# A change to a kernel

A Trainium2 kernel in raw Bass. Each change is traced through the code before it is run; then its result is given, and at the end why.

## The inputs

From the reference program:

~~~python
D_MODEL = 1024
BATCH = 1
SEQ = 1024
DEPTH = 2
CHUNK = 64
Q_BLOCK = 128
HEAD_DIM = 64
EPS = 1e-5
NEG = -1e30
A_HEADS = 4
A_V_DIM = 2 * HEAD_DIM
B_HEADS = 4
B_KV_HEADS = 2
B_GROUP = B_HEADS // B_KV_HEADS
B_WINDOW = 128
B_WIN_CHUNKS = B_WINDOW // CHUNK
C_HEADS = 4
N_ALIBI = A_HEADS + B_HEADS
D_MIX = A_HEADS * A_V_DIM + B_HEADS * HEAD_DIM + C_HEADS * HEAD_DIM
D_FF = 4 * D_MODEL
SPLIT_SIZES = (
    A_HEADS * 2 * HEAD_DIM,
    A_HEADS * 2 * HEAD_DIM,
    A_HEADS * A_V_DIM,
    B_HEADS * HEAD_DIM,
    B_KV_HEADS * HEAD_DIM,
    B_KV_HEADS * HEAD_DIM,
    C_HEADS * HEAD_DIM,
    C_HEADS * HEAD_DIM,
    C_HEADS * HEAD_DIM,
    C_HEADS,
)
D_IN = sum(SPLIT_SIZES)
kernel_name = "hybrid_diff_swa_sink_fox_block"
_drawn_inputs = setup_inputs
def setup_inputs(seed: int = 0) -> dict:
    key = jax.random.key(seed)
    ks = jax.random.split(key, 13)
    nrm = jax.random.normal
    f32 = jnp.float32
    x = nrm(ks[0], (BATCH, SEQ, D_MODEL), f32)
    w_in = nrm(ks[1], (DEPTH, D_MODEL, D_IN), f32) * D_MODEL ** -0.5
    a_lambda = 0.1 * nrm(ks[2], (DEPTH, 4, HEAD_DIM), f32)
    a_subln = 1.0 + 0.02 * nrm(ks[3], (DEPTH, A_V_DIM), f32)
    b_sinks = 0.5 * nrm(ks[4], (DEPTH, B_HEADS), f32)
    c_fbias = 3.0 + 0.5 * nrm(ks[5], (DEPTH, C_HEADS), f32)
    w_out = nrm(ks[6], (DEPTH, D_MIX, D_MODEL), f32) * D_MIX ** -0.5
    g_mix = 1.0 + 0.02 * nrm(ks[7], (DEPTH, D_MODEL), f32)
    g_mlp = 1.0 + 0.02 * nrm(ks[8], (DEPTH, D_MODEL), f32)
    w_up = nrm(ks[9], (DEPTH, D_MODEL, D_FF), f32) * D_MODEL ** -0.5
    w_down = nrm(ks[10], (DEPTH, D_FF, D_MODEL), f32) * D_FF ** -0.5
    g_final = 1.0 + 0.02 * nrm(ks[11], (D_MODEL,), f32)
    return {"x": x, "w_in": w_in, "a_lambda": a_lambda, "a_subln": a_subln, "b_sinks": b_sinks,
            "c_fbias": c_fbias, "w_out": w_out, "g_mix": g_mix, "g_mlp": g_mlp,
            "w_up": w_up, "w_down": w_down, "g_final": g_final}
def setup_inputs(seed=0):
    import zlib
    import numpy as np
    out = dict(_drawn_inputs(seed))
    spreads = {}
    factors = {'a_subln': 4.618, 'b_sinks': 37.517, 'g_final': 23.147, 'c_fbias': 22.976, 'g_mlp': 4.792}
    for name, (base, spread) in spreads.items():
        noise = np.random.default_rng([zlib.crc32(name.encode()), seed]).standard_normal(out[name].shape)
        drawn = base * np.exp(spread * noise) if base else spread * noise
        out[name] = __import__('jax').numpy.asarray(drawn.astype(out[name].dtype))
    for name, factor in factors.items():
        out[name] = (out[name] * factor).astype(out[name].dtype)
    return out
~~~

## The kernel

This version passes the check below. Parts that the changes do not touch are left out, as marked.

~~~python
import math
from contextlib import ExitStack
import numpy as np
import concourse.bass as bass
from concourse import mybir
F32 = mybir.dt.float32
F32R = mybir.dt.float32r
ALU = mybir.AluOpType
ACT = mybir.ActivationFunctionType
AX = mybir.AxisListType
P = 128
BANK = 512
KB = 1024
class Half:
    def __init__(self, index, step, units, slab=None, side=0):
        self.index, self.step, self.units, self.slab, self.side = index, step, units, slab, side
        self.blocks = sum(n for _, _, n in units)
        self.last = False
        self.used = None
        self.frees = 0
class Slot:
    def __init__(self, step, first, half):
        self.step, self.first, self.half = step, first, half
        self.values = None
        self.pieces, self.ends, self.ended, self.split = [], None, None, []
        self.turns_v = None
        self.summed = None
        self.unfold = None
        self.stored = None
        self.exps = []
        self.second = False
def hybrid_encoder(nc, x, w_in, a_lambda, a_subln, b_sinks, c_fbias, w_out, g_mix, g_mlp,
                   w_up, w_down, g_final, out):
    _, S, D = x.shape
    DEPTH = w_in.shape[0]
    HD = a_lambda.shape[2]
    AH, BH, CH = 4, b_sinks.shape[1], c_fbias.shape[1]
    F = w_up.shape[2]
    CHUNK = 64
    EPS = 1e-5
    NEG = -1e30
    NC = D // P
    NQ = S // P
    GROUPS = F // D
    assert (S, D, HD, F) == (1024, 1024, 64, 4096) and NC == 8 and NQ == 8 and DEPTH == 2
    OFF_AK = AH * 2 * HD
    OFF_AV = 2 * OFF_AK
    OFF_BQ = OFF_AV + AH * 2 * HD
    OFF_BK = OFF_BQ + BH * HD
    OFF_BV = OFF_BK + BH * HD // 2
    OFF_CQ = OFF_BV + BH * HD // 2
    OFF_CK = OFF_CQ + CH * HD
    OFF_CV = OFF_CK + CH * HD
    OFF_CF = OFF_CV + CH * HD
    D_IN = OFF_CF + CH
    assert D_IN == w_in.shape[2]
    F_ROW = P - CH
    ORDER = [("B", 0), ("B", 1), ("C", 0), ("C", 1), ("A", 0), ("A", 1), ("A", 2), ("A", 3)]
    PAIRS = len(ORDER)
    FIRST_A = 4
    SLOPE_A = [2.0 ** (-8.0 * (2 * h + 1) / (AH + BH)) for h in range(AH)]
    SLOPE_B = [2.0 ** (-8.0 * (2 * h + 2) / (AH + BH)) for h in range(BH)]
    SLOPES = [(SLOPE_B[n], SLOPE_B[2 + n]) if g == "B" else (1.0, 1.0) if g == "C" else (SLOPE_A[n],) * 2
              for g, n in ORDER]
    Q, K, V_ = 0, 1, 2
    SLABS = [None, (0, Q), (0, K), (0, V_), (1, Q), (2, K), (2, Q), (2, V_)]
    for p in range(3, PAIRS):
        SLABS += [(p, Q), (p, K), (p, V_)]
    IN = len(SLABS)
    OUT = IN
    EXTRA = IN + 4
    LATE = 6
    NPARTIAL = 4
    OFIN = [4, 5, 0, 1, 6, 2, 7, 3]
    FINAL_OUT_PS = [0, 1, 3, 0, 1, 3, 0, 1]
    NPLAIN = 2
    NP = (F // P - NPLAIN) // 2
    NFFN = NPLAIN + GROUPS * NC
    LOADS = IN + 9 + NFFN
    DONE = IN + 8 + NFFN
    EVACS = IN + NPARTIAL + 8 + NFFN
    FFN_LOAD, FFN_DONE, FFN_EVAC = IN + 9, IN + 8, IN + NPARTIAL + 8
    NSPLIT = IN - 1
    NTURNS = sum(1 for s in SLABS if s and s[1] == V_)
    def slab_of(p, kind):
        return SLABS.index((0 if ORDER[p][0] == "B" and kind != Q else p, kind))
    def q_slot(p):
        return p % 2
    def kv_slot(p):
        return 0 if ORDER[p][0] == "B" else (p + 1) % 2
    def chunk_of(slab):
        return (slab + NC // 2) % NC
    NT = PAIRS * NQ
    def window(t):
        p, i = t // NQ, t % NQ
        blocks = min(i + 1, 2) if ORDER[p][0] == "B" else i + 1
        return i + 1 - blocks, blocks
    def phases(t):
        return 1 if window(t)[1] <= 4 else 2
    PHASE0 = [sum(phases(u) for u in range(t)) for t in range(NT + 1)]
    NPHASE = PHASE0[NT]
    PIECES = {0: [2] * 8, 1: [3, 3, 2, 3, 3, 2, 0, 4], 2: [2, 2, 3, 3, 2, 4, 4, 4], 3: [4, 3, 3, 2, 2, 3, 3, 4],
              4: [4, 3, 3, 2, 3, 3, 2, 4], 5: [4, 3, 3, 2, 3, 3, 2, 4], 6: [4, 3, 3, 2, 3, 3, 2, 3],
              7: [3, 3, 3, 2, 2, 2, 3, 3]}
    MIX_AT = {53: [0, 1], 54: [2, 3], 55: [4, 5], 61: [6]}
    SCALE_AT = {FIRST_A * NQ + 2 * NQ + 3: (0, 2), FIRST_A * NQ + 3 * NQ + 2: (2, 3)}
    halves, slots = [], []
    def add_half(step, units, slab=None, side=0):
        halves.append(Half(len(halves), step, units, slab, side))
        return halves[-1]
# ... lines 111 to 134 left out
    MIX_LAST = [add_half(None, [(0, 4 * side, 4)], NC - 1, side) for side in range(2)]
    NHALF = len(halves)
# ... lines 137 to 147 left out
    NUSED = used
# ... lines 149 to 169 left out
    def folds(t):
        return ORDER[t // NQ][0] == "C"
    def load_of(done):
        return done if done < EXTRA else done + 1
# ... lines 174 to 208 left out
    def load_done(n):
        return n if n < EXTRA else n - 1
    FINAL_PS = (0, 1, 3)
    H = S // 2
    PROD = 7
    P1, P5, P6, P2, P7, P3, P4 = range(PROD)
    T1, T2, T3, T4 = range(4)
    C11, C22, C12, C21 = range(4)
    DOWN_PS = 0 if NP % 2 else 2
    U_ORDER = [4, 5, 6, 7, 0, 1, 2, 3]
    x_rows = x[0].rearrange("(b p) d -> p b d", p=P)
    out_rows = out[0].rearrange("(b p) d -> p b d", p=P)
    x_saved = nc.dram_tensor("x_saved", (P, NC, S), F32, kind="Internal").ap()
    cum_saved = nc.dram_tensor("cum_saved", (DEPTH, CH * S), F32, kind="Internal").ap()
    u_saved = nc.dram_tensor("u_saved", (F // P, P, S), F32, kind="Internal").ap()
    with ExitStack() as ctx:
        def sem(name):
            return ctx.enter_context(nc.semaphore(name))
        base = (nc.sbuf_base + 31) // 32 * 32
        def place(name, shape, offset, dtype=F32):
            return nc.alloc_sbuf_tensor_at(name, shape, dtype, offset=base + offset)
        W_AT, REGION_AT, PT_AT = 0, (20 * KB, 84 * KB), 148 * KB
        RMS_AT, TMP_AT, GATE_AT, X_AT, T_AT = 156 * KB, 160 * KB, 164 * KB, 168 * KB, 200 * KB
# ... lines 232 to 279 left out
        def small(name, shape, dtype=F32):
            t = place(name, shape, cursor[0], dtype)
            cursor[0] += (4 * int(np.prod(shape[1:])) + 31) // 32 * 32
            assert base + cursor[0] <= nc.sbuf_usable_end
            return t
# ... lines 285 to 291 left out
        NPAR = (2 * DEPTH + 1) * NC
# ... lines 293 to 317 left out
        ps = [ctx.enter_context(nc.psum_tensor(f"ps{i}", [P, 2 * BANK], F32)) for i in range(4)]
# ... lines 319 to 321 left out
        slab_done = sem("slab_done")
# ... lines 323 to 371 left out
        setup_pe = sem("setup_pe")
        par_loaded = sem("par_loaded")
        bc_loaded = sem("bc_loaded")
        out_done = sem("out_done")
        t_scaled = sem("t_scaled")
        t_made = sem("t_made")
        t_hi_done = sem("t_hi_done")
        t_split = sem("t_split")
        a_loaded = [sem(f"a_loaded{i}") for i in range(2)]
        a_summed = sem("a_summed")
        a_hi_done = sem("a_hi_done")
        a_split = sem("a_split")
        product = sem("product")
        c_copied = sem("c_copied")
        c_read = sem("c_read")
        c_added = sem("c_added")
        u_squared = sem("u_squared")
        ring_stored = [sem(f"ring_stored{i}") for i in range(2)]
        c_stored = [sem(f"c_stored{b}") for b in range(4)]
        u_loaded = [sem(f"u_loaded{i}") for i in range(4)]
        u_hi_done = sem("u_hi_done")
        block = ctx.enter_context(nc.Block())
        def w_dram(matrix, l):
            return matrix[l].rearrange("(c p) n -> p c n", p=P)
        def w_slot(l, done):
            return (DONE * l + done) % 2
        def bank_of(l, half):
            return (NHALF * l + half.index) % 2
        def pair_bank(n, which):
            if n % 2 == 0:
                return ps[2][:, 0:BANK] if which == "Z" else ps[3][:, 0:BANK] if which == "X" else ps[3][:, BANK:2 * BANK]
            return ps[1][:, 0:BANK] if which == "Z" else ps[0][:, 0:BANK] if which == "X" else ps[0][:, BANK:2 * BANK]
        def products(l, n, i):
            return PROD * (NP * l + n) + i + 1
        def free_slot(engine, l, n, i):
            if n:
                engine.wait_ge(product, products(l, n - 1, i))
            elif i == P6:
                engine.wait_ge(ring_stored[0], 16 * (NPLAIN // 2) * (l + 1))
            elif i == P7:
                engine.wait_ge(ring_stored[1], 16 * (NPLAIN // 2) * (l + 1))
            elif i in (P1, P2):
                engine.wait_ge(slab_done, DONE * l + FFN_DONE + NPLAIN - 1)
            elif i in (P3, P4):
                engine.wait_ge(slab_done, DONE * l + FFN_DONE + NPLAIN)
        def a_source(l, i):
            first, second = slice(0, P), slice(P, 2 * P)
            return {P1: a_raw[:, 0, :, first], P2: a_raw[:, 1, :, first], P4: a_raw[:, 1, :, second],
                    P5: s_sum[l][0][:], P6: s_sum[l][1][:], P7: s_sum[l][2][:], P3: s_sum[l][3][:]}[i]
        def at_slab(half):
            return slice(half.side * BANK, (half.side + 1) * BANK)
        @block.sync
        def _(sp):
# ... lines 425 to 434 left out
            def load(l, n, parts):
                if LOADS * l or not isinstance(n, int) or n:
                    sp.wait_ge(w_split, LOADS * l + n)
                for dst, src in parts:
                    sp.dma_start(dst, src).then_inc(w_loaded, 16)
            def halves_of(src):
                h = NC // 2
                return [(w_raw[:, h:NC], src[:, h:NC]), (w_raw[:, 0:h], src[:, 0:h])]
            for l in range(DEPTH):
                win = w_dram(w_in, l)
                def load_proj(s):
                    if s == 0:
                        return load(l, s, halves_of(win[:, :, D_IN - P:D_IN]))
                    p, kind = SLABS[s]
                    grp, n = ORDER[p]
                    if grp == "B" and kind == Q:
                        at = OFF_BQ + HD * n
                        return load(l, s, [(w_raw[:, :, g * HD:(g + 1) * HD],
                                            win[:, :, at + 2 * HD * g:at + 2 * HD * g + HD]) for g in range(2)])
                    c0 = {"A": (0, OFF_AK, OFF_AV), "B": (OFF_BQ, OFF_BK, OFF_BV), "C": (OFF_CQ, OFF_CK, OFF_CV)}[grp][kind]
                    c0 += 0 if grp == "B" else P * n
                    load(l, s, halves_of(win[:, :, c0:c0 + P]))
# ... lines 457 to 466 left out
                def load_out(k):
                    load(l, OUT + k if k < 4 else OUT + k + 1, halves_of(wo[:, :, k * P:(k + 1) * P]))
                def restore(c):
                    sp.wait_ge(turned, NHALF * l + mix_ready[c])
                    sp.dma_start(xt[:, c], x_saved[:, c]).then_inc(x_back[c], 16)
# ... lines 472 to 488 left out
                def load_a(n, h):
                    if n == 0:
                        sp.wait_ge(ss_done, 2 * l + 1)
                        sp.wait_ge(last_done, NPARTIAL * (l + 1))
                        if l:
                            sp.wait_ge(a_split, products(l - 1, NP - 1, P4))
                    else:
                        sp.wait_ge(a_split, products(l, n - 1, P6 if h == 0 else P4))
                    at = (NPLAIN + 2 * n) * P
                    sp.dma_start(a_raw[:, h], up_pair[h, :, :, at:at + 2 * P]).then_inc(a_loaded[h], 16)
                def store_ring(m):
                    sp.wait_ge(u_squared, (NPLAIN + 4 * NP) * l + m + 1)
                    sp.dma_start(u_saved[m], ring[m % 2][:]).then_inc(ring_stored[m % 2], 16)
                def store_block(n, b):
                    sp.wait_ge(u_squared, (NPLAIN + 4 * NP) * l + NPLAIN + 4 * n + b + 1)
                    m, side = NPLAIN + 2 * n + (b in (C21, C22)), H * (b in (C12, C22))
                    sp.dma_start(u_saved[m, :, side:side + H], c_block[l][b][:]).then_inc(c_stored[b], 16)
                def load_u(g, q):
# ... lines 507 to 509 left out
                    elif g == 0 and q < 4:
                        sp.wait_ge(product, products(l, NP - 1, P6 if q == 2 else P7))
                    else:
                        sp.wait_ge(u_split, count - 3)
# ... lines 514 to 519 left out
                def load_down(k):
                    load(l, FFN_LOAD + NPLAIN + k, halves_of(down[k // NC, k % NC]))
# ... lines 522 to 542 left out
                load_u(0, 2)
                sp.wait_ge(product, products(l, NP - 1, P5))
                load_down(0)
                store_block(NP - 1, C11)
# ... lines 547 to 583 left out
            def norm_squares(n):
                for k in range(NC):
                    pool.wait_ge(squared, NC * n + k + 1)
                    if k == 0:
                        if n:
                            pool.wait_ge(ss_done, n)
                        nc.gpsimd.tensor_tensor(sq_sum[:], ring[0][:], ones[:, 0:1].to_broadcast([P, S]),
                                                ALU.mult).then_inc(sq_added, 1)
                    else:
                        pool.wait_ge(sq_added, NC * n + k)
                        nc.gpsimd.tensor_tensor(sq_sum[:], sq_sum[:], ring[k % 2][:], ALU.add).then_inc(sq_added, 1)
            for l in range(DEPTH):
                def low_weights(n):
                    pool.wait_ge(w_hi_done, LOADS * l + n + 1)
                    j = w_slot(l, load_done(n))
                    for c in range(0, NC, 2):
                        low = nc.gpsimd.tensor_tensor(w_lo[:, j, c:c + 2], w_raw[:, c:c + 2], w_hi[:, j, c:c + 2].bitcast(F32),
                                                      ALU.subtract)
                    low.then_inc(w_split, 1)
                def scale_head(n):
                    pool.wait_ge(o_inv_done, 3 * l + (1 if n < 2 else 2))
                    for b in range(0, NQ, 2):
                        o = o_out[:, FIRST_A + n, b * P:(b + 2) * P].rearrange("p (b e) -> p b e", e=P)
                        scaled = nc.gpsimd.tensor_tensor(o, o, o_inv[:, n * NQ + b:n * NQ + b + 2].unsqueeze(2)
                                                         .to_broadcast([P, 2, P]), ALU.mult)
                    scaled.then_inc(o_scaled, 1)
# ... lines 610 to 626 left out
        def _(act):
            A = nc.scalar
            def split_load(l, n):
                act.wait_ge(w_loaded, 32 * LOADS * l + 32 * n + 32)
                if n == EXTRA:
                    A.activation(xw_hi[:].rearrange("p i k n -> p (i k) n"), w_raw[:, 0:2 * NPARTIAL],
                                 ACT.Copy).then_inc(w_hi_done, 1)
                    return
                d = load_done(n)
                if DONE * l + d > 1:
                    act.wait_ge(slab_done, DONE * l + d - 1)
                A.activation(w_hi[:, w_slot(l, d)], w_raw[:], ACT.Copy).then_inc(w_hi_done, 1)
            def prepare(n, k, c, h_hi, gain, square=True):
                A.activation(h_hi[:, c], xt[:, c], ACT.Copy,
                             scale=param[:, bass.ds(gain, 1)]).then_inc(h_hi_done, 1)
                if square:
                    if NC * n + k >= 2:
                        act.wait_ge(sq_added, NC * n + k - 1)
                    A.activation(ring[k % 2][:], xt[:, c], ACT.Square).then_inc(squared, 1)
            def spill(c):
                act.dma_start(x_saved[:, c], xt[:, c]).then_inc(x_spilled, 16)
            def root_mean_square(n):
                act.wait_ge(ss_done, n + 1)
                A.activation(rms_col[:], ps[2][:, 0:NQ], ACT.Sqrt, bias=eps[:, 0:1], scale=1.0 / D).then_inc(rms_done, 1)
            def rms_to_rows(n):
                act.wait_ge(rms_spread, n + 1)
                A.activation(inv_rms[:], ps[2][:], ACT.Copy).then_inc(rms_out, 1)
# ... lines 654 to 656 left out
            def first_squares(b):
                if b == 0:
                    for i in range(4):
                        act.wait_ge(x_loaded[i], 16)
                A.activation(first_sq[:, b], first_rows[:, b], ACT.Square, accum_out=row_sq[:, b:b + 1])
# ... lines 662 to 672 left out
            for l in range(DEPTH):
# ... lines 674 to 756 left out
                def rms_of_heads(n0, n1):
                    act.wait_ge(o_var, 3 * l + (1 if n0 == 0 else n0))
                    A.activation(o_inv[:, n0 * NQ:n1 * NQ], o_inv[:, n0 * NQ:n1 * NQ], ACT.Sqrt).then_inc(o_rms, 1)
# ... lines 760 to 789 left out
                def scale_t(c):
                    A.activation(t_raw[l][:, T3, c], xt[:, c, H:S], ACT.Copy,
                                 scale=param[:, 2 * NC * l + NC + c:2 * NC * l + NC + c + 1]).then_inc(t_scaled, 1)
                def t_high(i):
                    act.wait_ge(t_made, 8 * l + 4 + (T1, T3, T2, T4).index(i) + 1)
                    A.activation(t_hi[l][:, i], t_raw[l][:, i], ACT.Copy).then_inc(t_hi_done, 1)
                def square_ring(m):
                    act.wait_ge(evacuated, EVACS * l + FFN_EVAC + m + 1)
                    A.activation(ring[m % 2][:], ring[m % 2][:], ACT.Square).then_inc(u_squared, 1)
                def square_block(n, b):
                    act.wait_ge(c_added, 4 * (NP * l + n) + b + 1)
                    A.activation(c_block[l][b][:], c_block[l][b][:], ACT.Square).then_inc(u_squared, 1)
                def copy_out(n, i):
                    b, bank, sign = {P1: (C11, "X", 1.0), P5: (C22, "Z", -1.0), P6: (C12, "X", 1.0)}[i]
                    act.wait_ge(product, products(l, n, i))
                    if NP * l + n:
                        act.wait_ge(c_stored[b], 16 * (NP * l + n))
                    if n == 0:
                        act.wait_ge(slab_done, DONE * l + FFN_DONE + NPLAIN)
                    A.activation(c_block[l][b][:], pair_bank(n, bank), ACT.Copy, scale=sign).then_inc(c_copied, 1)
                def a_high(n, i):
                    free_slot(act, l, n, i)
                    if i in (P1, P2, P4):
                        act.wait_ge(a_loaded[0 if i == P1 else 1], 16 * (NP * l + n + 1))
                    else:
                        act.wait_ge(a_summed, 4 * (NP * l + n) + (P5, P6, P7, P3).index(i) + 1)
                    A.activation(a_hi[l][i][:], a_source(l, i), ACT.Copy).then_inc(a_hi_done, 1)
                def down_high(k):
                    act.wait_ge(w_loaded, 32 * (LOADS * l + FFN_LOAD + NPLAIN + k + 1))
                    if k < 2:
                        act.wait_ge(product, products(l, NP - 1, P2 if k == 0 else P4))
                    else:
                        act.wait_ge(slab_done, DONE * l + FFN_DONE + NPLAIN + k - 1)
                    A.activation(w_hi[:, w_slot(l, FFN_DONE + NPLAIN + k)], w_raw[:], ACT.Copy).then_inc(w_hi_done, 1)
                def u_high(g, q):
                    c = U_ORDER[q]
                    act.wait_ge(u_loaded[q % 4], 16 * ((GROUPS * NC * l + NC * g + q) // 4 + 1))
                    if g == 0:
                        act.wait_ge(product, products(l, NP - 1, P3 if c >= NC // 2 else P4))
                        if c < NC // 2:
                            for b in range(4):
                                act.wait_ge(c_stored[b], 16 * NP * (l + 1))
                    else:
                        act.wait_ge(slab_done, DONE * l + FFN_DONE + NPLAIN + NC * (g - 1))
                    A.activation(wide_hi[(l + 1 + g) % 2][:, c], stage[q % 4][:], ACT.Copy).then_inc(u_hi_done, 1)
                for c in range(NC // 2):
                    scale_t(c)
                root_mean_square(2 * l)
                t_high(T1)
                rms_to_rows(2 * l + 1)
                a_high(0, P1)
                t_high(T2)
                square_ring(0)
                t_high(T3)
                a_high(0, P5)
                a_high(0, P6)
                square_ring(1)
                a_high(0, P2)
                t_high(T4)
                copy_out(0, P1)
                copy_out(0, P5)
                a_high(0, P7)
                a_high(0, P3)
                a_high(0, P4)
                for n in range(NP - 1):
                    if n:
                        copy_out(n, P1)
                    a_high(n + 1, P1)
                    if n:
                        copy_out(n, P5)
                    copy_out(n, P6)
                    a_high(n + 1, P5)
                    a_high(n + 1, P6)
                    square_block(n, C11)
                    a_high(n + 1, P2)
                    a_high(n + 1, P7)
                    square_block(n, C22)
                    a_high(n + 1, P3)
                    square_block(n, C12)
                    a_high(n + 1, P4)
                    square_block(n, C21)
                copy_out(NP - 1, P1)
                copy_out(NP - 1, P5)
                copy_out(NP - 1, P6)
                square_block(NP - 1, C11)
                down_high(0)
# ... lines 876 to 915 left out
        def _(dve):
            V = nc.vector
# ... lines 918 to 939 left out
            def split_load(l, n):
                dve.wait_ge(w_hi_done, LOADS * l + n + 1)
                j = w_slot(l, load_done(n))
                V.tensor_tensor(w_lo[:, j], w_raw[:], w_hi[:, j].bitcast(F32), ALU.subtract).then_inc(w_split, 1)
            def h_low(count, hi, lo, c, gain):
                dve.wait_ge(h_hi_done, count)
                V.scalar_tensor_tensor(out=lo[:, c], in0=xt[:, c], scalar=param[:, gain:gain + 1],
                                       in1=hi[:, c].bitcast(F32), op0=ALU.mult, op1=ALU.subtract).then_inc(h_split, 1)
            def invert_rms(n):
                dve.wait_ge(rms_done, n + 1)
                V.reciprocal(rms_col[:], rms_col[:]).then_inc(rms_inverted, 1)
# ... lines 951 to 975 left out
            for l in range(DEPTH):
# ... lines 977 to 979 left out
                def evacuate(s):
                    dve.wait_ge(slab_done, DONE * l + s + 1)
                    if s > 1:
                        dve.wait_ge(split_done, NSPLIT * l + s - 1)
                    p, kind = SLABS[s]
                    src = ps[s % 2 if s < 4 else 1]
                    if kind == Q:
                        e = V.scalar_tensor_tensor(out=part[:], in0=src[:], scalar=q_scale[:, p:p + 1], in1=inv_rms[:],
                                                   op0=ALU.mult, op1=ALU.mult)
                    else:
                        e = V.tensor_tensor(part[:], src[:], inv_rms[:], ALU.mult)
                    e.then_inc(evacuated, 1)
# ... lines 992 to 1006 left out
                dve.wait_ge(rms_out, 2 * l + 1)
                dve.wait_ge(slab_done, DONE * l + 1)
                V.tensor_tensor(cum[96:P], ps[0][96:P], inv_rms[96:P], ALU.mult).then_inc(evacuated, 1)
                evacuate(1)
# ... lines 1011 to 1023 left out
                def lambdas():
                    dve.wait_ge(setup_act, 1)
                    for n in range(DEPTH):
                        lam_init = 0.8 - 0.6 * math.exp(-0.3 * n)
                        V.tensor_tensor(neg_lam[:, n:n + 1], lam_dot[:, 2 * n + 1:2 * n + 2], lam_dot[:, 2 * n:2 * n + 1],
                                        ALU.subtract)
                        V.drain()
                        V.tensor_scalar(neg_lam[:, n:n + 1], neg_lam[:, n:n + 1], -lam_init, None, ALU.add)
                    V.drain()
# ... lines 1033 to 1084 left out
                def invert_sums(t):
                    c = (2 * t) % 8
                    dve.wait_ge(exp_done, 2 * NT * l + 2 * t + 2)
                    if ORDER[t // NQ][0] == "B":
                        V.tensor_tensor(row_sum[:, c:c + 2], row_sum[:, c:c + 2], sink_exp[:, c:c + 2], ALU.add)
                        V.drain()
                    V.reciprocal(inv_sum[:, c:c + 2], row_sum[:, c:c + 2]).then_inc(inv_ready, 1)
# ... lines 1092 to 1104 left out
                def fold_values(t):
                    dve.wait_ge(pt_used, NUSED * l + max(h.used + 1 for h in halves if h.step == t))
                    at = BANK * (t % 2)
                    V.tensor_reduce(fold[:], ps[3][:, at:at + 4 * P].rearrange("p (m h q) -> p m q h", m=2, h=2), AX.X,
                                    ALU.add).then_inc(folded, 1)
# ... lines 1110 to 1127 left out
                def variances(n0, n1):
                    dve.wait_ge(o_squared, NQ * AH * l + NQ * n1)
                    h = slice(n0 * NQ, n1 * NQ)
                    V.scalar_tensor_tensor(out=o_inv[:, h], in0=a_sum[:, h], scalar=EPS, in1=a_sum[:, h],
                                           op0=ALU.mult, op1=ALU.mult)
                    V.drain()
                    V.scalar_tensor_tensor(out=o_inv[:, h], in0=o_sq[:, h], scalar=1.0 / P, in1=o_inv[:, h],
                                           op0=ALU.mult, op1=ALU.add).then_inc(o_var, 1)
                def invert_heads(n0, n1):
                    dve.wait_ge(o_rms, 3 * l + (1 if n0 == 0 else n0))
                    V.reciprocal(o_inv[:, n0 * NQ:n1 * NQ], o_inv[:, n0 * NQ:n1 * NQ]).then_inc(o_inv_done, 1)
                def add_out(k):
                    dve.wait_ge(x_back[k], 16 * (l + 1))
                    dve.wait_ge(slab_done, DONE * l + OUT + k + 1)
                    V.tensor_tensor(xt[:, k], ps[1][:], xt[:, k], ALU.add).then_inc(evacuated, 1)
                dve.wait_ge(x_spilled, 16 * NC * (l + 1))
# ... lines 1144 to 1191 left out
                for f, c in enumerate(OFIN):
# ... lines 1193 to 1196 left out
                    else:
                        dve.wait_ge(slab_done, DONE * l + OUT + c + 1)
                    V.tensor_tensor(xt[:, c], ps[FINAL_OUT_PS[f]][:], xt[:, c], ALU.add).then_inc(evacuated, 1)
                    h_low(2 * NC * l + NC + f + 1, h_hi, h_lo, c, 2 * NC * l + NC + c)
# ... lines 1201 to 1205 left out
                def make_t(k):
# ... lines 1207 to 1212 left out
                    t.then_inc(t_made, 1)
                    V.drain()
                    for c in pair:
                        t = V.scalar_tensor_tensor(out=raw[:, T3, c], in0=xt[:, c + 4, H:S], scalar=gain[:, c + 4:c + 5],
                                                   in1=raw[:, T3, c], op0=ALU.mult, op1=ALU.subtract)
                    t.then_inc(t_made, 1)
                    for c in pair:
                        t = V.scalar_tensor_tensor(out=raw[:, T2, c], in0=xt[:, c + 4, H:S], scalar=gain[:, c + 4:c + 5],
                                                   in1=raw[:, T1, c], op0=ALU.mult, op1=ALU.add)
                    t.then_inc(t_made, 1)
                    V.drain()
                    for c in pair:
                        t = V.scalar_tensor_tensor(out=raw[:, T4, c], in0=xt[:, c + 4, 0:H], scalar=gain[:, c + 4:c + 5],
                                                   in1=raw[:, T2, c], op0=ALU.mult, op1=ALU.subtract)
                    t.then_inc(t_made, 1)
                def t_low(i):
                    dve.wait_ge(t_hi_done, 4 * l + i + 1)
                    V.tensor_tensor(t_lo[l][:, i], t_raw[l][:, i], t_hi[l][:, i].bitcast(F32), ALU.subtract).then_inc(t_split, 1)
                def hidden(m):
                    dve.wait_ge(slab_done, DONE * l + FFN_DONE + m + 1)
                    if m >= 2:
                        dve.wait_ge(ring_stored[m % 2], 16 * ((NPLAIN * l + m) // 2))
                    V.scalar_tensor_tensor(out=ring[m % 2][:], in0=ps[m % 2][:], scalar=0.0, in1=inv_rms[:], op0=ALU.max,
                                           op1=ALU.mult).then_inc(evacuated, 1)
                def sum_a(n, k):
                    a11, a12 = a_raw[:, 0, :, 0:P], a_raw[:, 1, :, 0:P]
                    a21, a22 = a_raw[:, 0, :, P:2 * P], a_raw[:, 1, :, P:2 * P]
                    s1, s2, s3, s4 = [t[:] for t in s_sum[l]]
                    out, x, y, op = [(s1, a21, a22, ALU.add), (s2, s1, a11, ALU.subtract), (s3, a11, a21, ALU.subtract),
                                     (s4, s2, a12, ALU.subtract)][k]
                    if k == 0:
                        for h in range(2):
                            dve.wait_ge(a_loaded[h], 16 * (NP * l + n + 1))
                        if n == 0:
                            dve.wait_ge(slab_done, DONE * l + FFN_DONE + NPLAIN)
                    V.tensor_tensor(out, x, y, op).then_inc(a_summed, 1)
                def a_low(n, i):
                    dve.wait_ge(a_hi_done, products(l, n, i))
                    V.tensor_tensor(a_lo[l][i][:], a_source(l, i), a_hi[l][i][:].bitcast(F32),
                                    ALU.subtract).then_inc(a_split, 1)
                def add_block(n, b):
                    i, bank, copies, op = {C11: (P2, "Y", 1, ALU.add), C22: (P7, "X", 2, ALU.add), C12: (P3, "Z", 3, ALU.subtract)}[b]
                    dve.wait_ge(c_copied, 3 * (NP * l + n) + copies)
                    dve.wait_ge(product, products(l, n, i))
                    V.tensor_tensor(c_block[l][b][:], c_block[l][b][:], pair_bank(n, bank), op).then_inc(c_read, 1)
                def rectify(n, b):
                    rms = inv_rms[:, H * (b in (C12, C22)):H * (b in (C12, C22)) + H]
                    src = c_block[l][b][:]
                    if b == C21:
                        dve.wait_ge(product, products(l, n, P4))
                        if NP * l + n:
                            dve.wait_ge(c_stored[b], 16 * (NP * l + n))
                        src = pair_bank(n, "X")
                    V.scalar_tensor_tensor(out=c_block[l][b][:], in0=src, scalar=0.0, in1=rms, op0=ALU.max,
                                           op1=ALU.mult).then_inc(c_added, 1)
                def down_low(k):
                    dve.wait_ge(w_hi_done, LOADS * l + FFN_LOAD + NPLAIN + k + 1)
                    z = w_slot(l, FFN_DONE + NPLAIN + k)
                    V.tensor_tensor(w_lo[:, z], w_raw[:], w_hi[:, z].bitcast(F32), ALU.subtract).then_inc(w_split, 1)
                def u_low(g, q):
                    c, r = U_ORDER[q], (l + 1 + g) % 2
                    dve.wait_ge(u_hi_done, GROUPS * NC * l + NC * g + q + 1)
                    V.tensor_tensor(wide_lo[r][:, c], stage[q % 4][:], wide_hi[r][:, c].bitcast(F32),
                                    ALU.subtract).then_inc(u_split, 1)
                def add_down(k):
                    dve.wait_ge(slab_done, DONE * l + FFN_DONE + NPLAIN + k + 1)
                    c = k % NC
                    V.tensor_tensor(xt[:, c], ps[DOWN_PS + k % 2][:], xt[:, c], ALU.add).then_inc(evacuated, 1)
                make_t(0)
                invert_rms(2 * l + 1)
                make_t(1)
                V.drain()
                dve.wait_ge(rms_out, 2 * l + 2)
                hidden(0)
                t_low(T1)
                a_low(0, P1)
                t_low(T2)
                sum_a(0, 0)
                V.drain()
                sum_a(0, 1)
                a_low(0, P5)
                hidden(1)
                sum_a(0, 2)
                V.drain()
                sum_a(0, 3)
                a_low(0, P6)
                a_low(0, P2)
                t_low(T3)
                a_low(0, P7)
                a_low(0, P3)
                t_low(T4)
                a_low(0, P4)
                for n in range(NP):
                    ahead = n + 1 < NP
                    if ahead:
                        a_low(n + 1, P1)
                        sum_a(n + 1, 0)
                        V.drain()
                        sum_a(n + 1, 1)
                        a_low(n + 1, P5)
                    add_block(n, C11)
                    if ahead:
                        sum_a(n + 1, 2)
                    V.drain()
                    if ahead:
                        sum_a(n + 1, 3)
                    rectify(n, C11)
                    if ahead:
                        a_low(n + 1, P6)
                        a_low(n + 1, P2)
                    add_block(n, C22)
                    V.drain()
                    rectify(n, C22)
                    if ahead:
                        a_low(n + 1, P7)
                    else:
                        down_low(0)
                    add_block(n, C12)
                    V.drain()
                    rectify(n, C12)
                    if ahead:
                        a_low(n + 1, P3)
                    else:
                        u_low(0, 0)
                    rectify(n, C21)
                    if ahead:
                        a_low(n + 1, P4)
                for q in range(1, 7):
                    u_low(0, q)
# ... lines 1342 to 1354 left out
            invert_rms(2 * DEPTH)
            V.drain()
            for c in range(NC):
                dve.wait_ge(y_turned, c + 1)
# ... lines 1359 to 1361 left out
        def _(pe):
            T = nc.tensor
            def turn(src, dst, count, done):
                for b in range(count):
                    tr = T.transpose(dst[:, b * P:(b + 1) * P], src[:, b * P:(b + 1) * P], ident)
                tr.then_inc(done, 1)
            def sum_squares(n):
                pe.wait_ge(sq_added, NC * n + NC)
                for b in range(NQ):
                    mm = T.matmul(ps[2][:, b:b + 1], sq_sum[:, b * P:(b + 1) * P], ones[:], start=True, stop=True)
                mm.then_inc(ss_done, 1)
            def spread_rms(n):
                pe.wait_ge(rms_inverted, n + 1)
                for b in range(NQ):
                    mm = T.matmul(ps[2][:, b * P:(b + 1) * P], rms_col[:, b:b + 1].to_broadcast([P, P]), ident,
                                  start=True, stop=True)
                mm.then_inc(rms_spread, 1)
            def accumulate(p, w0, w1, h0, h1, start, stop):
                for n, (w, h) in enumerate(((w0, h0), (w0, h1), (w1, h0))):
                    for t in range(S // BANK):
                        mm = T.matmul(ps[p][:, bass.ts(t, BANK)], w, h[:, bass.ts(t, BANK)],
                                      start=(start and n == 0), stop=(stop and n == 2))
                return mm
# ... lines 1385 to 1387 left out
            def turn_x(c):
                if c % 2 == 0:
                    pe.wait_ge(x_loaded[c // 2], 16)
                if c >= 2:
                    pe.wait_ge(x_ready, c - 1)
                for b in range(NQ):
                    tr = T.transpose(ps[2 + c % 2][:, b * P:(b + 1) * P], first_rows[:, b, c * P:(c + 1) * P], ident_raw[:])
                tr.then_inc(x_turned, 1)
            for l in range(DEPTH):
# ... lines 1397 to 1400 left out
                def piece(s, c, p):
                    j = w_slot(l, s)
                    mm = accumulate(p, w_hi[:, j, c], w_lo[:, j, c], h_hi[:, c], h_lo[:, c], c == 0, c == NC - 1)
                    if c == NC - 1:
                        mm.then_inc(slab_done, 1)
                def project(s):
                    pe.wait_ge(w_split, LOADS * l + s + 1)
                    if EVACS * l + s > 1:
                        pe.wait_ge(evacuated, EVACS * l + s - 1)
                    for c in range(NC):
                        if s == 1 and c == NC // 2:
                            spread_rms(2 * l)
                        if s == 0:
                            pe.wait_ge(h_split, 2 * NC * l + c + 1)
                        piece(s, c, s % 2)
# ... lines 1416 to 1438 left out
                def scores(t, ph):
# ... lines 1440 to 1454 left out
                    if masked:
                        for j in range(2):
                            mm = T.matmul(ps[0][:, BANK * j + key1 - key0 - P:BANK * j + key1 - key0], ident_r[:], causal[:],
                                          start=False, stop=True)
                    mm.then_inc(scored, 1)
                def dense(pieces):
                    for s, c in pieces:
# ... lines 1462 to 1481 left out
                        if c == LATE - 1:
                            mm.then_inc(slab_done, 1)
                def turn_half(half):
                    if NHALF * l + half.index > 1:
# ... lines 1486 to 1505 left out
                def values(half):
# ... lines 1507 to 1517 left out
                    if grp == "C":
                        for j, b0, n in half.units:
                            o = ps[3][:, BANK * (t % 2) + 2 * P * j:BANK * (t % 2) + 2 * P * (j + 1)]
                            for b in range(b0, b0 + n):
# ... lines 1522 to 1524 left out
                                at += 1
                        mm.then_inc(pt_used, 1)
                        return
                    for j, b0, n in half.units:
                        o = ps[3][:, BANK * (t % 2) + 2 * w * j:BANK * (t % 2) + 2 * w * (j + 1)]
                        e = slice(0, P) if grp == "A" else slice(j * HD, (j + 1) * HD)
                        for b in range(b0, b0 + n):
# ... lines 1532 to 1535 left out
                            at += 1
                    mm.then_inc(pt_used, 1)
                def turn_values(t):
                    pe.wait_ge(folded, 2 * NQ * l + t - 2 * NQ + 1)
                    at = BANK * (t % 2)
                    for j in range(2):
                        tr = T.transpose(ps[3][:, at + P * j:at + P * (j + 1)], fold[:, j * P:(j + 1) * P], ident)
                    tr.then_inc(unfolded, 1)
                def out_piece(k, slab, p, start, stop):
                    j = w_slot(l, OUT + k)
                    return accumulate(p, w_hi[:, j, chunk_of(slab)], w_lo[:, j, chunk_of(slab)], wide_hi[here][:, slab],
                                      wide_lo[here][:, slab], start, stop)
# ... lines 1548 to 1587 left out
                pe.wait_ge(pt_split, NHALF * (l + 1))
                out_piece(4, NC - 1, 0, False, True).then_inc(slab_done, 1)
                out_piece(5, NC - 1, 1, False, True).then_inc(slab_done, 1)
                for f, k in enumerate(OFIN):
                    if f < 2:
                        continue
# ... lines 1594 to 1598 left out
                    if k < NPARTIAL:
                        for i in range(2):
                            mm = accumulate(p, xw_hi[:, i, k], xw_lo[:, i, k], wide_hi[here][:, LATE + i],
                                            wide_lo[here][:, LATE + i], i == 0, i == 1)
                        mm.then_inc(last_done, 1)
                        continue
                    pe.wait_ge(w_split, LOADS * l + OUT + k + 2)
                    for slab in range(NC):
                        mm = out_piece(k, slab, p, slab == 0, slab == NC - 1)
                    mm.then_inc(slab_done, 1)
                f_hi, f_lo = wide_hi[there], wide_lo[there]
                def up(m, between=None):
                    pe.wait_ge(w_split, LOADS * l + FFN_LOAD + 1 + m)
                    pe.wait_ge(evacuated, EVACS * l + FFN_EVAC - 1 + m)
                    z = w_slot(l, FFN_DONE + m)
                    for n, c in enumerate(OFIN):
                        if n == NC // 2 and between:
                            between()
                        if m == 0:
                            pe.wait_ge(h_split, 2 * NC * l + NC + n + 1)
                        mm = accumulate(m % 2, w_hi[:, z, c], w_lo[:, z, c], f_hi[:, c], f_lo[:, c], n == 0, n == NC - 1)
                    mm.then_inc(slab_done, 1)
                def multiply(n, i, bank, h_hi, h_lo, start):
                    pe.wait_ge(a_split, products(l, n, i))
                    out = pair_bank(n, bank)
                    for c in range(NC // 2):
                        w0, w1 = a_hi[l][i][:, c], a_lo[l][i][:, c]
                        for k, (w, h) in enumerate(((w0, h_hi), (w0, h_lo), (w1, h_hi))):
                            mm = T.matmul(out, w, h[:, c], start=(start and c == 0 and k == 0),
                                          stop=(c == NC // 2 - 1 and k == 2), skip_group_check=not start)
                    mm.then_inc(product, 1)
                def pair(n):
                    done = NP * l + n
                    first, second, lower, upper = slice(0, H), slice(H, S), slice(0, NC // 2), slice(NC // 2, NC)
                    tt_hi, tt_lo = t_hi[l], t_lo[l]
                    if n == 0:
                        pe.wait_ge(rms_out, 2 * l + 2)
                    if n == 1:
                        pe.wait_ge(evacuated, EVACS * l + FFN_EVAC + NPLAIN)
                    if n >= 2:
                        pe.wait_ge(c_added, 4 * (done - 2) + 4)
                    multiply(n, P1, "X", f_hi[:, lower, first], f_lo[:, lower, first], True)
                    if n == 0:
                        pe.wait_ge(t_split, 4 * l + 1)
                    multiply(n, P5, "Z", tt_hi[:, T1], tt_lo[:, T1], True)
                    if n == 0:
                        pe.wait_ge(t_split, 4 * l + 2)
                    pe.wait_ge(c_copied, 3 * done + 1)
                    multiply(n, P6, "X", tt_hi[:, T2], tt_lo[:, T2], False)
                    multiply(n, P2, "Y", f_hi[:, upper, first], f_lo[:, upper, first], True)
                    pe.wait_ge(c_copied, 3 * done + 3)
                    if n == 0:
                        pe.wait_ge(t_split, 4 * l + 3)
                    multiply(n, P7, "X", tt_hi[:, T3], tt_lo[:, T3], False)
                    multiply(n, P3, "Z", f_hi[:, upper, second], f_lo[:, upper, second], False)
                    if n == 0:
# ... lines 1655 to 1657 left out
                def down(k):
# ... lines 1659 to 1663 left out
                    else:
                        pe.wait_ge(evacuated, EVACS * l + FFN_EVAC + NPLAIN + k - 1)
                    z = w_slot(l, FFN_DONE + NPLAIN + k)
                    for n, c in enumerate(U_ORDER):
                        if k % NC == 0:
                            pe.wait_ge(u_split, GROUPS * NC * l + NC * g + n + 1)
                        mm = accumulate(DOWN_PS + k % 2, w_hi[:, z, c], w_lo[:, z, c], u_hi[:, c], u_lo[:, c], n == 0, n == NC - 1)
                    mm.then_inc(slab_done, 1)
                up(0)
                sum_squares(2 * l)
# ... lines 1674 to 1687 left out
_INS = ["x", "w_in", "a_lambda", "a_subln", "b_sinks", "c_fbias", "w_out", "g_mix", "g_mlp", "w_up", "w_down", "g_final"]
def kernel(**inputs):
# ... lines 1690 to 1693 left out
    for name in _INS:
        a = np.ascontiguousarray(inputs[name])
        arrays[f"in_{name}_dram"] = a
        args.append(nc.dram_tensor(f"in_{name}_dram", a.shape, mybir.dt.from_np(a.dtype), kind="ExternalInput").ap())
    shape = inputs["x"].shape
    args.append(nc.dram_tensor("out_0_dram", shape, F32, kind="ExternalOutput").ap())
# ... lines 1700 to 1703 left out
~~~

## The check

Each version is built for the chip and then run in the instruction-level simulator with its race detector on. The run must end, and the outputs must be finite and agree with the reference within bounds. A version can fail by a data race, a semaphore race, a deadlock, NaN or inf, wrong values, a read of memory that it has not written, or a refusal by the build. The simulator fills memory that was never written with NaN and refuses most reads of bytes that still belong to an earlier tile.

## Change 1, to the kernel above

~~~diff
--- before.py
+++ after.py
@@ -384,6 +384,7 @@
         product = sem("product")
         c_copied = sem("c_copied")
         c_read = sem("c_read")
+        h_spent = sem("h_spent")
         c_added = sem("c_added")
         u_squared = sem("u_squared")
         ring_stored = [sem(f"ring_stored{i}") for i in range(2)]
@@ -840,24 +841,25 @@
                 a_high(0, P1)
                 t_high(T2)
                 square_ring(0)
+                a_high(0, P5)
                 t_high(T3)
-                a_high(0, P5)
                 a_high(0, P6)
+                a_high(0, P2)
                 square_ring(1)
-                a_high(0, P2)
+                copy_out(0, P1)
                 t_high(T4)
-                copy_out(0, P1)
+                a_high(0, P7)
                 copy_out(0, P5)
-                a_high(0, P7)
                 a_high(0, P3)
                 a_high(0, P4)
+                copy_out(0, P6)
                 for n in range(NP - 1):
                     if n:
                         copy_out(n, P1)
                     a_high(n + 1, P1)
                     if n:
                         copy_out(n, P5)
-                    copy_out(n, P6)
+                        copy_out(n, P6)
                     a_high(n + 1, P5)
                     a_high(n + 1, P6)
                     square_block(n, C11)
@@ -1244,7 +1246,7 @@
                         for h in range(2):
                             dve.wait_ge(a_loaded[h], 16 * (NP * l + n + 1))
                         if n == 0:
-                            dve.wait_ge(slab_done, DONE * l + FFN_DONE + NPLAIN)
+                            dve.wait_ge(h_spent, l + 1)
                     V.tensor_tensor(out, x, y, op).then_inc(a_summed, 1)
                 def a_low(n, i):
                     dve.wait_ge(a_hi_done, products(l, n, i))
@@ -1286,16 +1288,16 @@
                 hidden(0)
                 t_low(T1)
                 a_low(0, P1)
-                t_low(T2)
                 sum_a(0, 0)
                 V.drain()
                 sum_a(0, 1)
                 a_low(0, P5)
-                hidden(1)
+                t_low(T2)
                 sum_a(0, 2)
                 V.drain()
                 sum_a(0, 3)
                 a_low(0, P6)
+                hidden(1)
                 a_low(0, P2)
                 t_low(T3)
                 a_low(0, P7)
@@ -1304,25 +1306,36 @@
                 a_low(0, P4)
                 for n in range(NP):
                     ahead = n + 1 < NP
-                    if ahead:
+                    if ahead and n:
                         a_low(n + 1, P1)
                         sum_a(n + 1, 0)
                         V.drain()
                         sum_a(n + 1, 1)
                         a_low(n + 1, P5)
                     add_block(n, C11)
-                    if ahead:
+                    if ahead and n:
                         sum_a(n + 1, 2)
                     V.drain()
-                    if ahead:
+                    if ahead and n:
                         sum_a(n + 1, 3)
                     rectify(n, C11)
-                    if ahead:
+                    if ahead and n:
                         a_low(n + 1, P6)
                         a_low(n + 1, P2)
                     add_block(n, C22)
                     V.drain()
                     rectify(n, C22)
+                    if ahead and n == 0:
+                        a_low(n + 1, P1)
+                        sum_a(n + 1, 0)
+                        V.drain()
+                        sum_a(n + 1, 1)
+                        a_low(n + 1, P5)
+                        sum_a(n + 1, 2)
+                        V.drain()
+                        sum_a(n + 1, 3)
+                        a_low(n + 1, P6)
+                        a_low(n + 1, P2)
                     if ahead:
                         a_low(n + 1, P7)
                     else:
@@ -1611,12 +1624,14 @@
                     pe.wait_ge(w_split, LOADS * l + FFN_LOAD + 1 + m)
                     pe.wait_ge(evacuated, EVACS * l + FFN_EVAC - 1 + m)
                     z = w_slot(l, FFN_DONE + m)
-                    for n, c in enumerate(OFIN):
+                    for n, c in enumerate(range(NC) if m == NPLAIN - 1 else OFIN):
                         if n == NC // 2 and between:
                             between()
                         if m == 0:
                             pe.wait_ge(h_split, 2 * NC * l + NC + n + 1)
                         mm = accumulate(m % 2, w_hi[:, z, c], w_lo[:, z, c], f_hi[:, c], f_lo[:, c], n == 0, n == NC - 1)
+                        if m == NPLAIN - 1 and c == NC // 2 - 1:
+                            mm.then_inc(h_spent, 1)
                     mm.then_inc(slab_done, 1)
                 def multiply(n, i, bank, h_hi, h_lo, start):
                     pe.wait_ge(a_split, products(l, n, i))
~~~

### Trace

1. The diff, in order.
   - A semaphore `h_spent` is added.
   - The ACT prologue is reordered. `a_high(0, P5)` goes before T3, `a_high(0, P2)` before `square_ring(1)`, and `copy_out(0, P1)` before T4. `a_high(0, P7)` goes before `copy_out(0, P5)`, and `copy_out(0, P6)` moves before the loop, whose own copy is now under `if n:`.
   - `sum_a` at n=0 waits `h_spent` >= l+1 instead of `slab_done` of up(1).
   - The DVE prologue moves `t_low(T2)` and `hidden(1)` later.
   - The DVE loop at n=0 does the pair-1 sums and lows after `rectify(0, C22)`.
   - `up(1)` walks c in 0..7 and increments `h_spent` at c=3.

2. Counts. NPLAIN=2, so NP=(32-2)/2=15. `h_spent` is raised when m==1 and c==3, once per layer: 1 after l=0, 2 after l=1. The waits ask for 1 and 2. c=3 is not the last trip, so `slab_done` still goes on the matmul of c=7. `start` and `stop` follow n, 0 and 7, and all eight chunks are visited once. The `h_split` waits by arrival order belong to m=0. up(1) follows it on PE, so every chunk of `f_hi`/`f_lo` is ready in any order. The sum order changes only fp32 rounding.

3. What may `sum_a(0, 0)` overwrite while up(1) runs on? The placement of `s_sum` is in left-out lines, so the printed waits are used to bound it.
   - `pair(0)` later reads `f_hi[:, lower, first]`, `f_hi[:, upper, first]` and `f_hi[:, upper, second]`, and `f_lo` alike. Pair 1 reads the same parts again after the sums are written, so the sums cannot lie there.
   - Only lower/second is spare in the f region: 4 chunks x 2 KB in each of hi and lo, 16 KB. `s_sum` needs 4 x 2 KB and `c_block` 4 x 2 KB.
   - The other candidate is up(1)'s weight slot (4 KB hi, 4 KB lo). `free_slot` makes P3 and P4 wait for up(1), and `down_high` waits P4 for k=1, so that slot is filled by P3 and P4: 4 tiles x 2 KB = 8 KB.
   - So the sums sit in lower/second, chunks 0..3. The increment is on the last matmul of `accumulate` for c=3, after both banks' reads. The Trainium skill's TensorE page says matmuls complete in program order, so chunks 0..3 are finished when it fires. The reorder to `range(NC)` is what lets it fire before chunks 4..7 are read; OFIN ended on 3.

4. Did the removed wait also protect something downstream? `a_high(0, P5)` has no `free_slot` wait at n=0 and relied on `a_summed` >= 1, which used to imply up(1) complete.
   - SP waits `products(l, NP - 1, P5)` before `load_down(0)`, which writes `w_raw`. This points to P5's hi and lo (4 KB) living in `w_raw`.
   - Its earlier readers are the high and low split of up(1)'s weights. up(1) begins with `pe.wait_ge(w_split, LOADS * l + FFN_LOAD + 1 + m)`, so `h_spent` still lies behind that split. The chain w_split, h_spent, a_summed, a_high orders the write.
   - P6 and P7 wait `ring_stored`. P2 waits up(0), P3 and P4 wait up(1), and `copy_out` at n=0 waits up(1). Those guards remain in their own functions.

5. Does the prologue deadlock?
   - DVE runs hidden(0), t_low(T1), a_low(P1), then sum_a(0,0) on `h_spent`. PE reaches c=3 of up(1) before `between` at n=4, and DVE has already passed `rms_out` 2l+2, so this does not block.
   - ACT runs a_high(P1), T2, square_ring(0), then a_high(P5) on a_summed 1, which is met. T3 has `t_made` from make_t. a_high(P6) needs a_summed 2 and `ring_stored[0]`; square_ring(0) came first. a_high(P2) needs `a_loaded[1]`, already demanded by sum_a(0,0).
   - DVE's a_low(P6) is then free, and hidden(1) runs. ACT's square_ring(1) needs hidden(1), which depends on nothing after a_high(P6).
   - copy_out(0,P1) needs product P1: up(1) done, `rms_out`, a_split 1. T4 is not needed. a_high(P7) needs `ring_stored[1]`, after square_ring(1).

6. Counting order.
   - `a_hi_done` rises P1,P5,P6,P2,P7,P3,P4 on ACT and `a_split` in the same order on DVE, matching indices 0..6.
   - T1..T4 keep their order on both. `c_copied` stays P1,P5,P6; `evacuated` stays hidden(0), hidden(1); `u_squared` stays ring 0, ring 1.
   - The loop skips copy_out(0,P6), which ran once before it. n=1..13 run it inside, and n=14 runs it after.

7. n=0 on DVE.
   - add_block(0,C11) waits c_copied 1 and product P2. add_block(0,C22) waits c_copied 2 and product P7. PE's P7 waits c_copied 3, which is copy_out(0,P6).
   - If that copy were behind a_high(1,P5), a cycle would close through sum_a(1,0), now after rectify(0,C22). It is not: ACT issues copy_out(0,P6) before the loop. Its product P6 needs c_copied 1, t_split 2 and a_split P6, all earlier.
   - ACT then does a_high(1,P1) and waits at a_high(1,P5) for a_summed 5. DVE gets through both rectifies, then a_low(1,P1), sum 0, drain, sum 1. ACT's square_block(0,C11) follows a_high(1,P6) as before, and SP needs no square earlier than it did. a_high(1,P7) needs a_summed 7 and product(0,P7), and both arrive.
   - pair(0)'s tail is partly left out; nothing printed makes it await pair-1 operands.

8. Same-engine hazards on DVE. The skill's VectorE page warns that back-to-back dependence needs a fence.
   - sum 0 to sum 1 through s1: a drain is between. sum 1 to sum 3 through s2: the drain after sum 2 covers it, in both moved groups.
   - add_block C11 to rectify C11, and C22 alike: drains stand. a_low(P5) reads s1 behind a drain. a_low(P6) comes after the second drain.

9. Reuse of `a_raw`. load_a(1,0) waits a_split of (0,P6). All four sums precede a_low(0,P6) on DVE, and a_high(0,P1) is long done. load_a(1,1) waits P4, the last. Half 0 is never refilled under a reader.

10. PSUM.
    - hidden(1), now later, reads `ps[1]`, while pair(0) writes `ps[2]` and `ps[3]`. pair(1) uses `ps[0]` and `ps[1]` only after `evacuated` FFN_EVAC+2.
    - copy_out(0,P6) reads X between product P6 and P7's c_copied 3 wait, and P2 writes Y, the other bank of `ps[3]`. No shared bank.

11. Weighing. No fault follows from the printed lines. The riskiest new access is sum_a(0,0) writing `s_sum` during the second half of up(1). It is closed by `mm.then_inc(h_spent, 1)` at c=3 together with the ascending chunk order. The remaining doubt is the unseen placement. The forecast is a pass.

Verdict before the run: it passes the check (chance of passing: 88 in 100).

### Result

The version passed the check.

## Why change 1 passed

A near version failed with a data race:

~~~text
RaceCondition: Single-core race (core 0)
READ(s_sum0_1_114) without proper synchronization with prior op WRITE(s_sum0_1_114) which is DVE instruction #1072, but this READ is only synchronized with DVE instructions through #1071.
Prior Instruction I-7369 : DVE TensorTensor out=[dt.float32@s_sum0_1_114_set:[[512, 128], [1, 512]]] in=[dt.float32@s_sum0_0_113_set:[[512, 128], [1, 512]], dt.float32@a_raw_89_set:[[2048, 128], [256, 4], [1, 128]]] op=AluOpType.subtract  update:S[a_summed]++1
[cut]
~~~

From that version to this one:

~~~diff
--- before.py
+++ after.py
@@ -1295,4 +1295,5 @@
                 t_low(T2)
                 sum_a(0, 2)
+                V.drain()
                 sum_a(0, 3)
                 a_low(0, P6)
~~~

The easiest place to break is the DVE prologue, where the order of the sums, lows and `hidden(1)` changes. `sum_a(0, 1)` writes s2 as s1 minus a11, and `sum_a(0, 3)` computes s4 as s2 minus a12, reading s2 on the same engine. `sum_a` waits for no earlier sum when k is 3.

Between them stand `a_low(0, P5)` and `t_low(T2)`. The first waits on `a_hi_done`, and ACT's `a_high(0, P5)` needed only `a_summed` for the first sum. The second waits on `t_hi_done`. Neither shows that s2 is written. The `V.drain()` after `sum_a(0, 2)` is what orders the pair.

The near version lacks exactly that line. Its message names the prior write, DVE instruction #1072: a subtract from s_sum0_0 and a_raw into s_sum0_1, raising `a_summed`, which is `sum_a(0, 1)` in layer 0. The read is ordered only through #1071. The reader is cut off; it is likely `sum_a(0, 3)`.

The deciding rule, from the message, is that program order on DVE does not order a read after a write. The Trainium skill's VectorE page agrees that the pipeline flush gives no such safety, yet reports that one intervening DVE op removed the stale read it measured. Here three stand between, so harm on the chip is open (not run).

The trace in hindsight. The forecast was right. Step 8 decided it: it paired sum 1 with sum 3 through s2 and closed it with the drain after sum 2, the line the near version lacks. Step 3 rested on left-out placements and on the left-out P4 multiply when it put `s_sum` in the spare quarter, and step 4 guessed that P5's tiles lie in `w_raw`. The pass shows no conflict the checker can see there, but it does not confirm those addresses. It also settles the doubt in step 7 about the unprinted tail of `pair(0)`: no deadlock arose.

To carry over. When DVE instructions are reordered around a chain of sums, trace each value to its same-engine reader and check that a drain, or a wait implying that particular write, stands between; a wait covering only an earlier sum is not enough.
